# A change to a kernel

A Trainium2 kernel in Tile for eight cores. Each change is traced through the code before it is run; then its result is given, and at the end why.

## The inputs

From the reference program:

~~~python
D_MODEL = 1024
BATCH = 1
SEQ = 512
DEPTH = 2
GRID_W = 64
CTX_LEN = 256
Q_BLOCK = 128
ROPE_BASE = 10000.0
LN_EPS = 1e-6
MLA_HEADS = 6
MLA_NOPE = 64
MLA_ROPE = 32
MLA_V = 64
MLA_Q_RANK = 256
MLA_KV_RANK = 128
DIFF_HEADS = 4
DIFF_DIM = 48
DIFF_V = 2 * DIFF_DIM
HY_CH = 256
HY_ORDER = 2
HY_BANDS = 16
HY_EMB = 1 + 2 * HY_BANDS
HY_FILTER_HIDDEN = 64
HY_TARGET = 1e-2
HY_FAST_DECAY_PCT = 0.3
HY_SLOW_DECAY_PCT = 1.5
HY_MIN_RATE = -math.log(HY_TARGET) / HY_SLOW_DECAY_PCT
HY_MAX_RATE = -math.log(HY_TARGET) / HY_FAST_DECAY_PCT
D_FF = 4 * D_MODEL
N_MOD = 6
D_MIX = MLA_HEADS * MLA_V + DIFF_HEADS * DIFF_V + HY_CH
IN_MLA = MLA_Q_RANK + MLA_KV_RANK + MLA_ROPE
IN_DIFF = 2 * DIFF_HEADS * 2 * DIFF_DIM + DIFF_HEADS * DIFF_V
IN_HY = (HY_ORDER + 1) * HY_CH
D_IN = IN_MLA + IN_DIFF + IN_HY
kernel_name = 'hybrid_mla_diffattn_hyena_dit'
F32 = jnp.float32
~~~

The reference program's inputs, by name, type and shape, before any split over the cores:

~~~text
x: bfloat16 [1, 512, 1024]
c: bfloat16 [1, 1024]
ctx: bfloat16 [1, 256, 1024]
c_ctx: bfloat16 [1024]
w_mod: bfloat16 [2, 1024, 6144]
b_mod: bfloat16 [2, 6144]
w_in: bfloat16 [2, 1024, 2336]
mla_q_norm: bfloat16 [2, 256]
w_q_up: bfloat16 [2, 256, 576]
mla_kv_norm: bfloat16 [2, 128]
w_kv_up: bfloat16 [2, 128, 768]
diff_lambda: bfloat16 [2, 4, 48]
diff_subln: bfloat16 [2, 96]
hy_conv_w: bfloat16 [2, 3, 768]
hy_conv_b: bfloat16 [2, 768]
hy_fw1: bfloat16 [2, 33, 64]
hy_fb1: bfloat16 [2, 64]
hy_fw2: bfloat16 [2, 64, 64]
hy_fb2: bfloat16 [2, 64]
hy_fw3: bfloat16 [2, 64, 1024]
hy_fb3: bfloat16 [2, 1024]
hy_bias: bfloat16 [2, 2, 256]
w_out: bfloat16 [2, 1024, 1024]
b_out: bfloat16 [2, 1024]
ln1_g: bfloat16 [2, 1024]
ln1_b: bfloat16 [2, 1024]
w_ff1: bfloat16 [2, 1024, 4096]
b_ff1: bfloat16 [2, 4096]
w_ff2: bfloat16 [2, 4096, 1024]
b_ff2: bfloat16 [2, 1024]
ln2_g: bfloat16 [2, 1024]
ln2_b: bfloat16 [2, 1024]
~~~

## The kernel

This version passes the check below. Parts that the changes do not touch are left out, as marked.

~~~python
import math
import ml_dtypes
import numpy as np
import concourse.bass as bass
from concourse import mybir
BF = mybir.dt.bfloat16
F32 = mybir.dt.float32
AF = mybir.ActivationFunctionType
AL = mybir.AluOpType
AX = mybir.AxisListType
G8 = [list(range(8))]
ALPHA = 4.0 ** 0.25
EPS = 1e-6
CORES = ("core_a", "core_b", "hbm")
def input_shard_spec():
    return {
        "x": (None, CORES, None),
        "ctx": (None, CORES, None),
        "w_ff1": (None, None, CORES),
        "b_ff1": (None, CORES),
        "w_ff2": (None, CORES, None),
    }
def _bf(a):
    return np.ascontiguousarray(a.astype(np.float32)).astype(ml_dtypes.bfloat16)
def _dft(n):
    t = np.arange(n, dtype=np.float64)
    w = 2.0 * math.pi * (t + 0.5) / (2 * n)
    sh = np.outer(t + 0.5, w)
    un = np.outer(t, w)
    mats = np.stack([np.cos(sh), np.sin(sh), np.cos(un), np.sin(un)])
    return _bf(mats.reshape(4, n // 128, 128, n).transpose(2, 0, 1, 3))
def _tables():
    T = {}
# ... lines 34 to 36 left out
    for l in (512, 256):
        t = np.arange(l, dtype=np.float64)
        ang = (2 * math.pi / l) * t[:, None] * np.arange(1, 17)[None, :]
        emb.append(np.concatenate([(t / l)[:, None], np.cos(ang), np.sin(ang)], -1))
    e = np.concatenate(emb, 0).T
    parts = []
# ... lines 43 to 45 left out
    T["emb"] = np.ascontiguousarray(np.concatenate(parts, 0))
    lo = -math.log(1e-2) / 1.5
    hi = -math.log(1e-2) / 0.3
    rates = np.linspace(lo, hi, 256)
    win = []
    for l in (512, 256):
        t = np.arange(l, dtype=np.float64)
        w = np.exp(-(t / l)[:, None] * rates[None, :])
        wb = w.copy()
        wb[0] = 0.0
# ... lines 56 to 65 left out
    for base in (0, 64):
        for d in range(48):
            half, i, second = d // 24, (d % 24) % 12, (d % 24) >= 12
            ang = pos[half] * inv12[i]
            cs[base + d] = np.cos(ang)
            sn[base + d] = np.sin(ang)
# ... lines 72 to 81 left out
    for r in range(8):
        for tt in range(64):
            for half, p in enumerate((r, tt)):
                ang = p * inv8
                for s2 in range(2):
                    sl = slice(half * 16 + s2 * 8, half * 16 + s2 * 8 + 8)
                    m[tt, r, 0, sl] = np.cos(ang)
                    m[tt, r, 1, sl] = np.sin(ang) * (1.0 if s2 else -1.0)
    m = np.tile(m[:, :, :, None, :], (1, 1, 1, 7, 1)).reshape(96, 8, 448)
# ... lines 91 to 95 left out
def kernel(tc, ins, outs):
    nc = tc.nc
    V, S, P, T = nc.vector, nc.scalar, nc.gpsimd, nc.tensor
    tabs = {k: nc.inline_tensor(v, name="tab_" + k) for k, v in _tables().items()}
    pid = nc.sync.partition_id()
    with (
        tc.sbuf_pool(name="sb", bufs=1) as sb,
        tc.psum_pool(name="pa", bufs=8) as pa,
    ):
# ... lines 105 to 108 left out
        def psum(shape=(128, 512), dt=F32):
            return pa.tile(list(shape), dt, name=unit[0], tag="A")
        def psumb():
            return psum((128, 1024), BF)
        _n = [0]
        def st(shape, dt=BF, name=None, tag=None):
            _n[0] += 1
            nm = name or ("t%d" % _n[0])
            return sb.tile(list(shape), dt, name=nm, tag=tag or nm)
        def mm(out, lhsT, rhs, start, stop):
            lastmm[0] = T.matmul(out, lhsT=lhsT, rhs=rhs, start=start, stop=stop)
        lastmm = [None]
        def gated(load, ins=None):
            first[0] = (ins or lastmm[0]).ins
            load()
            first[0] = None
        first = [None]
        def dma(**kw):
            d = nc.sync.dma_start(**kw)
            if first[0] is not None:
                tc.add_manual_dep(d.ins, first[0].name, mybir.DependencyInfo(mybir.DependencyClass.Sync, mybir.DependencyReason.DATA), reason="paced load")
                first[0] = None
            return d
        def bc(ap, shape):
            return ap.to_broadcast(list(shape))
        XS, CS = slice(0, 64), slice(64, 96)
        SL = (XS, CS)
        TN = (64, 32)
        crow = st([16, 128], name="crow")
        dma(out=crow[0:8, :], in_=ins["c"][0].rearrange("(k p) -> k p", p=128))
        dma(out=crow[8:16, :], in_=ins["c_ctx"][:].rearrange("(k p) -> k p", p=128))
        ident = st([128, 128], name="ident")
        dma(out=ident[:], in_=tabs["ident"][:])
        xtok = st([96, 1024], name="xtok", tag="f_h1")
        dma(out=xtok[0:64, :], in_=ins["x"][0])
        wmv = [ins["w_mod"][l].rearrange("(k p) f -> p k f", p=128) for l in range(2)]
        def load_wm(l, lo, n, tag):
            t = st([128, 8, n], name="wm%d_%d" % (l, lo), tag=tag)
            dma(out=t[:], in_=wmv[l][:, :, bass.ds(pid * n + lo, n)])
            return t
        dma(out=xtok[64:96, :], in_=ins["ctx"][0])
        wmA0 = load_wm(0, 0, 256, "wmA")
        bmrow = st([96, 128], name="bmrow")
        dma(out=bmrow[:], in_=ins["b_mod"][:].rearrange("l (k p) -> (l k) p", p=128))
        emb = st([99, 768], name="emb", tag="hid")
        dma(out=emb[:], in_=tabs["emb"][:])
        fw1b = st([99, 2, 64], name="fw1b")
        for a in range(3):
            dma(out=fw1b[33 * a:33 * a + 33], in_=ins["hy_fw1"][:].rearrange("l k f -> k l f"))
        frow = st([2, 128], name="frow")
        dma(out=frow[0:1, :], in_=ins["hy_fb1"][:].rearrange("l f -> (l f)").unsqueeze(0))
        dma(out=frow[1:2, :], in_=ins["hy_fb2"][:].rearrange("l f -> (l f)").unsqueeze(0))
        W = [K() for _ in range(2)]
        def load_mla_in(l):
            w = W[l]
            w.win = ins["w_in"][l].rearrange("(k p) f -> p k f", p=128)
            w.mla = st([128, 8, 416], name="w_mla")
            dma(out=w.mla[:], in_=w.win[:, :, 0:416])
        def load_mla_up(l):
            w = W[l]
            w.qup = st([128, 2, 576], name="w_qup")
            dma(out=w.qup[:], in_=ins["w_q_up"][l].rearrange("(k p) f -> p k f", p=128))
            w.kvup = st([128, 768], name="w_kvup")
            dma(out=w.kvup[:], in_=ins["w_kv_up"][l])
        wsl = st([128, 8, 304], name="w_sl")
        P.memset(wsl[:, :, 48:64], 0.0)
        def load_sl_h(l):
            w = W[l]
            w.sl = wsl
            for j in range(3):
                dma(out=w.sl[:, :, 112 + 32 * j:144 + 32 * j], in_=w.win[:, :, bass.ds(pid * 32 + 1568 + 256 * j, 32)])
        def load_sl_d(l):
            w = W[l]
            dma(out=w.sl[:, :, 0:48], in_=w.win[:, :, bass.ds(pid * 48 + 416, 48)])
            dma(out=w.sl[:, :, 64:112], in_=w.win[:, :, bass.ds(pid * 48 + 800, 48)])
            dma(out=w.sl[:, :, 208:304], in_=w.win[:, :, bass.ds((pid // 2) * 96 + 1184, 96)])
        load_mla_in(0)
        fw2b = st([128, 64], name="fw2b")
        dma(out=fw2b[:], in_=ins["hy_fw2"][:].rearrange("l k f -> (l k) f"))
        hrow = st([10, 96], name="hrow")
        dma(out=hrow[0:6, :].rearrange("p (j c) -> p j c", j=3),
            in_=ins["hy_conv_w"][:].rearrange("l t (j c) -> (l t) j c", j=3)[:, :, bass.ds(pid * 32, 32)])
        dma(out=hrow[8:10, :].rearrange("p (j c) -> p j c", j=3),
            in_=ins["hy_conv_b"][:].rearrange("l (j c) -> l j c", j=3)[:, :, bass.ds(pid * 32, 32)])
        dma(out=hrow[6:8, :], in_=ins["diff_subln"][:])
        qrow = st([14, 128], name="qrow")
        dma(out=qrow[0:4, :], in_=ins["mla_q_norm"][:].rearrange("l (k p) -> (l k) p", p=128))
        dma(out=qrow[4:6, :], in_=ins["mla_kv_norm"][:])
        dma(out=qrow[6:14, :], in_=ins["b_ff1"][:].rearrange("l (k p) -> (l k) p", p=128))
        load_sl_h(0)
        fw3b = st([128, 4, 32], name="fw3b")
        win = st([128, 6, 2, 32], F32, name="win")
        f3v = ins["hy_fw3"][:].rearrange("l k (o c) -> (l k) o c", o=4)
        fb3b = st([1, 2, 4, 32], name="fb3b")
        hbb = st([1, 2, 2, 32], name="hbb")
        mrope = st([96, 2, 7, 32], name="mrope")
        dcos = st([112, 512], name="dcos")
        dsin = st([112, 512], name="dsin")
        dperm = st([112, 112], name="dperm")
        dik = st([112, 48], name="dik")
        X = K()
        def load_first():
            load_sl_d(0)
            load_mla_up(0)
            dma(out=fw3b[:], in_=f3v[:, :, bass.ds(pid * 32, 32)])
            dma(out=fb3b[:], in_=ins["hy_fb3"][:].rearrange("l (o c) -> l o c", o=4)[:, :, bass.ds(pid * 32, 32)].unsqueeze(0))
            dma(out=hbb[:], in_=ins["hy_bias"][:, :, bass.ds(pid * 32, 32)].unsqueeze(0))
            dma(out=win[:].rearrange("p t d c -> p t (d c)"), in_=tabs["win"][:, :, bass.ds(pid * 64, 64)])
            dma(out=dperm[:], in_=tabs["dperm"][:])
            dma(out=dcos[:], in_=tabs["dcos"][:])
            dma(out=dsin[:], in_=tabs["dsin"][:])
            dma(out=dik[:], in_=tabs["dik"][:])
            dma(out=mrope[:].rearrange("p a b c -> p (a b c)"), in_=tabs["mrope"][:, bass.ds(pid, 1), :].squeeze(1))
            load_dftu()
        def load_dftu():
            X.dftxu = st([128, 2, 4, 512], name="dftxu", tag="w_ff2")
            for a in range(2):
                dma(out=X.dftxu[:, a], in_=tabs["dftx"][:, 2 + a])
        def load_dft():
            X.dftx = st([128, 2, 4, 512], name="dftx")
            for a in range(2):
                dma(out=X.dftx[:, a], in_=tabs["dftx"][:, a])
            X.dftc = st([128, 4, 2, 256], name="dftc")
            dma(out=X.dftc[:], in_=tabs["dftc"][:])
        def load_mod():
            X.lamr = st([128, 2, 4, 48], name="lamr")
            dma(out=X.lamr[:], in_=ins["diff_lambda"][:].partition_broadcast(128))
            X.prow = st([96, 128], name="prow")
            for i, nm in enumerate(["b_out", "ln1_g", "ln1_b", "ln2_g", "ln2_b", "b_ff2"]):
                dma(out=X.prow[16 * i:16 * i + 16, :], in_=ins[nm][:].rearrange("l (k p) -> (l k) p", p=128))
            X.wmB0 = load_wm(0, 2048, 512, "wmB0")
        def load_mod1():
            X.wmA1 = load_wm(1, 0, 256, "wmA")
            X.wmB1 = load_wm(1, 2048, 512, "wmB1")
        def load_out(l):
            w = W[l]
            w.om = st([128, 3, 1024], name="w_om")
            w.od = st([96, 4, 1024], name="w_od")
            w.oh = st([128, 2, 1024], name="w_oh")
            dma(out=w.om[:], in_=ins["w_out"][l][0:384].rearrange("(k p) f -> p k f", p=128))
            for r in range(8):
                dma(out=w.oh[16 * r:16 * r + 16], in_=ins["w_out"][l][768 + 32 * r:800 + 32 * r].rearrange("(j c) f -> c j f", c=16))
            dma(out=w.od[:], in_=ins["w_out"][l][384:768].rearrange("(k p) f -> p k f", p=96))
        def load_ff1(l):
            w = W[l]
            w.ff1 = st([128, 8, 512], name="w_ff1")
            for a in range(2):
                dma(out=w.ff1[:, :, 256 * a:256 * a + 256], in_=ins["w_ff1"][l].rearrange("(k p) f -> p k f", p=128)[:, :, 256 * a:256 * a + 256])
        def load_ff2(l):
            w = W[l]
            w.ff2 = st([128, 4, 1024], name="w_ff2")
            for a in range(2):
                dma(out=w.ff2[:, :, 512 * a:512 * a + 512], in_=ins["w_ff2"][l].rearrange("(k p) f -> p k f", p=128)[:, :, 512 * a:512 * a + 512])
        avg = st([128, 128], name="avg")
        V.memset(avg[:], 1.0 / 1024)
        ones = st([128, 128], name="ones")
        V.memset(ones[:], 1.0)
        zer = st([128, 128], name="zer")
        V.memset(zer[:], 0.0)
        avg96 = st([96, 96], name="avg96")
        V.memset(avg96[:], 1.0 / 96)
        def transpose_to(dst, src, n_in):
            ps = psumb()
            cols = src.shape[1]
            T.transpose(ps[0:cols, 0:n_in], src, ident[0:n_in, 0:n_in])
            V.tensor_copy(out=dst, in_=ps[0:cols, 0:n_in])
        def gather(every, mine):
            with tc.collective(replica_groups=G8, shared_outs=[every], sems=1) as cc:
                inc = cc.remote_dma_broadcast_einops(every, mine, remote_sem=cc.sems[0], repeat="R p f -> S p R f")
                cc.wait_inc(cc.sems[0], inc, acquire=[every])
        def gather_tokens(own, j):
            t = st([128, 8, 8 * TN[j]], tag=("hallx", "hallc")[j])
            with tc.collective(replica_groups=G8, shared_outs=[t[:]], sems=1) as cc:
                inc = cc.remote_dma_broadcast_einops(t[:].rearrange("p k (r t) -> p k r t", r=8), own[:, :, SL[j]], remote_sem=cc.sems[0], repeat="R p k t -> S p k R t")
                cc.wait_inc(cc.sems[0], inc, acquire=[t[:]])
            return t
        sT = st([128, 2, 8], name="sT")
        ps = psumb()
        T.transpose(ps[:, 0:16], crow[:], ident[0:16, 0:16])
        ce = st([128, 16], F32, name="ce")
        S.activation(out=ce[:], in_=ps[:, 0:16], func=AF.Exp, scale=-1.0)
        V.tensor_scalar_add(ce[:], ce[:], 1.0)
        V.reciprocal(out=ce[:], in_=ce[:])
        V.tensor_tensor(out=sT[:].rearrange("p a b -> p (a b)"), in0=ps[:, 0:16], in1=ce[:], op=AL.mult)
        def modpart(wms, bufname):
            ps = psum()
            o = 0
            for wm in wms:
                for m in range(wm.shape[2] // 128):
                    for k in range(8):
                        mm(ps[:, o:o + 2], wm[:, k, 128 * m:128 * m + 128], sT[:, :, k], k == 0, k == 7)
                    o += 2
            mine = st([128, o], F32, name=bufname + "m")
            V.tensor_copy(out=mine[:], in_=ps[:, 0:o])
            every = st([128, 8, o], F32, name=bufname)
            gather(every[:], mine[:])
            return every
        MOD = [st([128, 48, 2], F32, name="MOD%d" % l) for l in range(2)]
        def modfin(l, every, off, lo, n):
            V.tensor_tensor(
                out=MOD[l][:, lo:lo + n, :].rearrange("p (r m) c -> p r m c", r=8),
                in0=every[:, :, off:off + n // 4].rearrange("p r (m c) -> p r m c", c=2),
                in1=bc(bm[:, 48 * l + lo:48 * l + lo + n].rearrange("p (r m) -> p r m", r=8).unsqueeze(3), [128, 8, n // 8, 2]), op=AL.add)
        def f32t(nm, j):
            return st([128, 8, TN[j]], F32, tag="%s%d" % (nm, j))
        def ln_norm(j, y, yb, in_psum=False, split=False):
            N = TN[j]
            yield
            ps = psum()
            for k in range(8):
                mm(ps[:, 0:2 * N], avg[:], yb[:, k].rearrange("p a t -> p (a t)"), k == 0, k == 7)
            msq = st([128, N], F32, tag="ln_msq%d" % j)
            S.activation(out=msq[:], in_=ps[:, 0:N], func=AF.Square)
            var = st([128, N], F32, tag="ln_var%d" % j)
            V.tensor_tensor(out=var[:], in0=ps[:, N:2 * N], in1=msq[:], op=AL.subtract)
            last = V.tensor_scalar(out=var[:], in0=var[:], scalar1=0.0, scalar2=EPS, op0=AL.max, op1=AL.add)
            S.activation(out=var[:], in_=var[:], func=AF.Ln)
            rs = st([128, N], F32, tag="ln_rs%d" % j)
            lnexp[0] = S.activation(out=rs[:], in_=var[:], func=AF.Exp, scale=-0.5)
            mu = ps[:, 0:N]
            if in_psum:
                mu = st([128, N], F32, tag="ln_mu%d" % j)[:]
                S.activation(out=mu, in_=ps[:, 0:N], func=AF.Copy)
            d = f32t("ln_d", j)
            with tc.issue_after(last.ins):
                if in_psum:
                    for a in range(2):
                        V.tensor_tensor(out=d[:, 4 * a:4 * a + 4], in0=y[a], in1=bc(mu.unsqueeze(1), [128, 4, N]), op=AL.subtract)
                else:
                    V.tensor_tensor(out=d[:], in0=y, in1=bc(mu.unsqueeze(1), [128, 8, N]), op=AL.subtract)
            if split:
                yield
            lnlast[0] = V.tensor_tensor(out=d[:], in0=d[:], in1=bc(rs[:].unsqueeze(1), [128, 8, N]), op=AL.mult)
            return d
        lnexp, lnlast = [None], [None]
        def affine(out, n, sc, bi, half=None):
            for k in range(8) if half is None else range(4 * half, 4 * half + 4):
                if k in (1, 5, 7):
                    alast[0] = S.activation(out=out[:, k], in_=n[:, k], func=AF.Identity, scale=sc(k), bias=bi(k))
                else:
                    vlast[0] = V.tensor_scalar(out=out[:, k], in0=n[:, k], scalar1=sc(k), scalar2=bi(k), op0=AL.mult, op1=AL.add)
        alast, vlast = [None], [None]
        def stat_rows(j, y, yb, a):
            sl = slice(4 * a, 4 * a + 4)
            S.activation(out=yb[:, sl, 1, :], in_=y, func=AF.Square)
            V.tensor_copy(out=yb[:, sl, 0, :], in_=y)
        def drain(g):
            while True:
                try:
                    next(g)
                except StopIteration as e:
                    return e.value
        def once(f):
            f()
            yield
        def loads(*fs):
            for f in fs:
                gated(f)
                yield
        def run(gens, order, keep=()):
            for nm in order.split():
                if nm in gens:
                    unit[0] = nm + "_"
                    try:
                        next(gens[nm])
                    except StopIteration:
                        del gens[nm]
            for nm in list(gens):
                if nm not in keep:
                    unit[0] = nm + "_"
                    drain(gens.pop(nm))
        xT = [f32t("xr_a", 0), f32t("xr_a", 1)]
        yb = [st([128, 8, 2, TN[j]], tag="yb%d" % j) for j in range(2)]
        pvs = []
        for j in range(2):
            ps = psumb()
            N = TN[j]
            for k in range(8):
                T.transpose(ps[:, N * k:N * k + N], xtok[SL[j], 128 * k:128 * k + 128], ident[SL[j], SL[j]])
            pvs.append(ps[:, 0:8 * N].rearrange("p (k t) -> p k t", k=8))
            S.activation(out=yb[j][:, :, 1, :], in_=pvs[j], func=AF.Square)
            V.tensor_copy(out=yb[j][:, :, 0, :], in_=pvs[j])
        for j in range(2):
            V.tensor_copy(out=xT[j][:], in_=pvs[j])
        lns = [ln_norm(j, xT[j][:], yb[j], split=True) for j in range(2)]
        for j in range(2):
            next(lns[j])
            next(lns[j])
            if j == 0:
                modA0 = modpart([wmA0], "modA0")
        nrm = [drain(g_) for g_ in lns]
        bm = st([128, 96], F32, name="bm")
        transpose_to(bm[:], bmrow[:], 96)
        modfin(0, modA0, 0, 0, 16)
        def modulate(l, j, n, hown, si):
            affine(hown[:, :, SL[j]], n, lambda k: W[l].S[:, si, k, j:j + 1], lambda k: MOD[l][:, 24 * si + k, j:j + 1])
        def prep_scale(l, si):
            w = W[l]
            if si == 0:
                w.S = st([128, 2, 8, 2], F32, name="S%d" % l)
            V.tensor_scalar_add(w.S[:, si], MOD[l][:, 24 * si + 8:24 * si + 16, :], 1.0)
        prep_scale(0, 0)
        hown = st([128, 8, 96], tag="hown")
        for j in range(2):
            modulate(0, j, nrm[j], hown, 0)
        gated(load_first, vlast[0])
        H = [st([128, 8, 512], tag="hallx"), st([128, 8, 256], tag="hallc")]
        with tc.collective(replica_groups=G8, shared_outs=[H[0][:], H[1][:]], sems=2) as cc:
            incs = [cc.remote_dma_broadcast_einops(H[j][:].rearrange("p k (r t) -> p k r t", r=8), hown[:, :, SL[j]], remote_sem=cc.sems[j], repeat="R p k t -> S p k R t") for j in range(2)]
            for j in range(2):
                cc.wait_inc(cc.sems[j], incs[j], acquire=[H[j][:]])
        ident32 = st([128, 128], F32, name="ident32")
        P.tensor_copy(out=ident32[:], in_=ident[:])
        I2P = 1.0 / (2 * math.pi)
        MAGIC = 12582912.0
        fcol = st([128, 2], F32, name="fcol")
        fsc = st([128, 2], F32, name="fsc")
        qcol = st([128, 14], F32, name="qcol")
        hcol = st([96, 10], F32, name="hcol")
        fw2 = st([128, 128], F32, name="fw2")
        P.memset(fw2[:], 0.0)
        for l in range(2):
            P.tensor_copy(out=fw2[64 * l:64 * l + 64, 64 * l:64 * l + 64], in_=fw2b[64 * l:64 * l + 64, :])
        SF = K()
        FS = ((0, 512), (512, 256))
        def sin_feats():
            transpose_to(fcol[:], frow[:], 2)
            V.tensor_scalar_mul(fsc[:], fcol[:], I2P)
            S.preload_act_table_set("trig_and_small")
            for stg in range(2):
                u = st([128, 768], F32, tag="ckt32")
                nn = st([128, 768], F32, tag="f_nn")
                h = st([128, 768], F32, name="f_h%d" % stg, tag=("f_h1" if stg else "ckt32"))
                for lo, n in FS:
                    sl = slice(lo, lo + n)
                    ps = psum()
                    if stg == 0:
                        mm(ps[:, 0:n], fw1b[:].rearrange("p a b -> p (a b)"), emb[:, sl], True, True)
                    else:
                        mm(ps[:, 0:n], fw2[:], SF.h[:, sl], True, True)
                    S.activation(out=u[:, sl], in_=ps[:, 0:n], func=AF.Identity, scale=I2P, bias=fsc[:, stg:stg + 1])
                    V.tensor_scalar(out=nn[:, sl], in0=u[:, sl], scalar1=MAGIC, scalar2=MAGIC, op0=AL.add, op1=AL.subtract)
                    V.tensor_tensor(out=nn[:, sl], in0=nn[:, sl], in1=u[:, sl], op=AL.subtract)
                if stg == 0:
                    transpose_to(hcol[:], hrow[:], 10)
                    transpose_to(qcol[:], qrow[:], 14)
                yield
                for lo, n in FS:
                    S.activation(out=h[:, lo:lo + n], in_=nn[:, lo:lo + n], func=AF.Sin, scale=-6.283185)
                SF.h = h
                if stg == 0:
                    yield
            S.preload_act_table_set("natural_log_exp_and_others")
        pcol = st([128, 6, 2, 8], F32, name="pcol")
        def prep_mla(l):
            w = W[l]
            w.q2n = st([128, 2, 6, 64], name="w_q2n")
            w.q2r = st([128, 2, 6, 32], name="w_q2r")
# ... lines 467 to 473 left out
            ps = psumb()
            kv = w.kv2[:].rearrange("p (h d) -> p h d", d=128)
            uk_in = st([128, 6, 64], name="uk_in")
            V.tensor_copy(out=uk_in[:], in_=kv[:, :, 0:64])
            for j in range(3):
                T.transpose(ps[:, 128 * j:128 * j + 128], uk_in[:, 2 * j:2 * j + 2, :].rearrange("p a b -> p (a b)"), ident[:])
            V.tensor_copy(out=w.uk[:].rearrange("p a b -> p (a b)"), in_=ps[:, 0:384])
        def prep_hy(l):
            w = W[l]
            li = 0.8 - 0.6 * math.exp(-0.3 * l)
            w.sub = st([96, 1], F32, name="w_sub%d" % l)
            V.tensor_scalar_mul(w.sub[:], hcol[:, 6 + l:7 + l], 1.0 - li)
        def prep_gates(l):
            w = W[l]
            M = MOD[l]
            w.b1 = qcol[:, 6 + 4 * l:10 + 4 * l]
            w.gb = []
            for gi, bi in ((2, 0), (5, 5)):
                g = M[:, 8 * gi:8 * gi + 8, :]
                gbias = st([128, 8, 2], F32, name="gbias%d_%d" % (l, gi))
                V.tensor_tensor(out=gbias[:], in0=g, in1=bc(pcol[:, bi, l, :].unsqueeze(2), [128, 8, 2]), op=AL.mult)
                w.gb.append((g, gbias))
        fw3 = st([128, 128], F32, name="fw3")
        ff3 = st([1, 2, 128], F32, name="ff3")
        def prep_first():
            prep_mla(0)
            yield
            V.tensor_copy(out=fw3[:], in_=fw3b[:].rearrange("p a b -> p (a b)"))
            V.tensor_copy(out=ff3[:].rearrange("p a b -> p (a b)"), in_=fb3b[:].rearrange("p a b c -> p (a b c)"))
            prep_hy(0)
        onef = st([1, 128], F32, name="onef")
        V.memset(onef[:], 1.0)
        on512 = st([1, 128], name="on512")
        V.memset(on512[:], 1.0 / 512)
        on256 = st([1, 128], name="on256")
        V.memset(on256[:], 1.0 / 256)
        def filters(l, nt, base, dft, inv, nm):
            kw = st([128, nt, 2, 2, 32], F32, tag="f_nn")
            for i in range(nt):
                ps = psum()
                mm(ps[:, 0:128], SF.h[64 * l:64 * l + 64, 128 * (base + i):128 * (base + i) + 128], fw3[64 * l:64 * l + 64, :], True, False)
                mm(ps[:, 0:128], onef[:], ff3[:, l, :], False, True)
                V.tensor_tensor(out=kw[:, i], in0=ps[:, 0:128].rearrange("p (o d c) -> p o d c", o=2, d=2),
                                in1=bc(win[:, base + i].unsqueeze(1), [128, 2, 2, 32]), op=AL.mult)
            yield
            ab = st([128, nt, 2, 2, 32], BF, tag="f_ab")
            S.activation(out=ab[:], in_=kw[:], func=AF.Abs)
            sm = st([128, nt, 2, 32], BF, tag="f_s")
            V.tensor_tensor(out=sm[:], in0=kw[:, :, :, 0, :], in1=kw[:, :, :, 1, :], op=AL.add)
            df = st([128, nt, 2, 32], BF, tag="f_d")
            V.tensor_tensor(out=df[:], in0=kw[:, :, :, 0, :], in1=kw[:, :, :, 1, :], op=AL.subtract)
            ps = psum()
            for i in range(nt):
                for d in range(2):
                    mm(ps[:, 0:64], ones[:], ab[:, i, :, d, :], i == 0 and d == 0, i == nt - 1 and d == 1)
            mm(ps[:, 64:128], (on512 if inv == 512 else on256)[:], hbb[:, l].rearrange("p a b -> p (a b)"), True, True)
            rn = st([128, 128], F32, tag="f_rn")
            V.tensor_copy(out=rn[:, 64:128], in_=ps[:, 64:128])
            V.tensor_scalar_mul(rn[:, 0:64], ps[:, 0:64], float(inv))
            V.reciprocal(out=rn[:, 0:64], in_=rn[:, 0:64])
            yield
            dft = dft() if callable(dft) else dft
            KR = st([128, nt, 2, 32], F32, name="KR" + nm)
            KS = st([128, nt, 2, 32], F32, name="KS" + nm)
            for mat, src, dst in ((0, sm, KR), (1, df, KS)):
                ps = psum()
                for f in range(nt):
                    for i in range(nt):
                        mm(ps[:, 64 * f:64 * f + 64], dft[:, mat, i, 128 * f:128 * f + 128], src[:, i].rearrange("p a b -> p (a b)"), i == 0, i == nt - 1)
                V.tensor_tensor(out=dst[:].rearrange("p f o c -> p f (o c)"), in0=ps[:, 0:64 * nt].rearrange("p (f c) -> p f c", c=64),
                                in1=bc(rn[:, 0:64].unsqueeze(1), [128, nt, 64]), op=AL.mult)
            V.tensor_tensor(out=KR[:].rearrange("p f o c -> p f (o c)"), in0=KR[:].rearrange("p f o c -> p f (o c)"),
                            in1=bc(rn[:, 64:128].unsqueeze(1), [128, nt, 64]), op=AL.add)
            KF[nm] = (KR, KS)
            yield
# ... lines 549 to 558 left out
        KF = {}
        def residual(l, gi, j, x):
            xb = f32t("xb", j)
            for k in range(8):
                V.tensor_scalar(out=xb[:, k], in0=x[:, k], scalar1=ALPHA, scalar2=W[l].gb[gi][1][:, k, j:j + 1], op0=AL.mult, op1=AL.add)
            return xb
        def mod_rest():
# ... lines 566 to 575 left out
            for ll in range(2):
                li = 0.8 - 0.6 * math.exp(-0.3 * ll)
                V.tensor_scalar(out=nlam[:, ll:ll + 1], in0=le[:, ll, 1:2], scalar1=le[:, ll, 0:1], scalar2=li, op0=AL.subtract, op1=AL.subtract)
            prep_gates(0)
# ... lines 580 to 582 left out
        R = K()
        R.xb0 = [None, None]
        def mod_next():
            modB1 = modpart([X.wmA1, X.wmB1], "modB1")
            yield
            modfin(1, modB1, 0, 0, 16)
            modfin(1, modB1, 4, 16, 32)
            prep_gates(1)
            prep_scale(1, 0)
            prep_scale(1, 1)
        nlam = st([128, 2], F32, name="nlam")
        R.hown = hown
        def layer(l, gens):
            w = W[l]
            ctxq = l == 0
            NT = 96 if ctxq else 64
            CL = (0, 1) if ctxq else (0,)
            w.io = K()
            def mla_pre(io):
                p1 = psum()
                for k in range(8):
                    mm(p1[0:96, 0:416], R.hown[:, k, :], w.mla[:, k, :], k == 0, k == 7)
                ssq = st([96, 2], F32, tag="m_ssq")
                junk = st([96, 256], BF, tag="m_junk")
# ... lines 607 to 666 left out
                yield
                for half in range(2):
                    pq = psum()
                    for i in range(3):
                        b0 = 64 * half
                        mm(pq[:, 96 * i:96 * i + 96], w.uk[b0:b0 + 64, i, :], qn[b0:b0 + 64, i, :], True, True)
                    pqv = pq[:, 0:288].rearrange("p (a b) -> p a b", b=96)
                    S.activation(out=qaf[:, 0:384].rearrange("p (h t) -> p h t", h=6)[:, half:6:2], in_=pqv[:, :, 0:64], func=AF.Copy)
                    if ctxq:
                        S.activation(out=qaf[:, 384:576].rearrange("p (h t) -> p h t", h=6)[:, half:6:2], in_=pqv[:, :, 64:96], func=AF.Copy)
                io.qaf, io.ckx = qaf, ckx
                yield
# ... lines 679 to 681 left out
            def hyena(nt, dft, nm, to, tn, tg):
# ... lines 683 to 700 left out
                for o in range(2):
                    yield
                    KR, KS = KF[nm]
# ... lines 704 to 768 left out
            def diff_v():
                for i0, i1, src in ((0, 2, 0), (2, 4, 0), (4, 6, 1)):
                    ps = psum()
                    for i in range(i0, i1):
                        c0 = 128 * (i - (4 if i0 == 4 else 0))
                        for k in range(8):
                            mm(ps[:, 96 * (i - i0):96 * (i - i0) + 96], H[src][:, k, c0:c0 + 128], w.sl[:, k, 208:304], k == 0, k == 7)
                    S.activation(out=vt[:, i0:i1].rearrange("p a b -> p (a b)"), in_=ps[:, 0:192], func=AF.Copy)
                    yield
# ... lines 778 to 835 left out
            def mla_att(io):
# ... lines 837 to 846 left out
                def scores(o_, lo, n, klo, kn):
                    mm(o_, qaf[:, lo:lo + n], ckx[:, klo:klo + kn], True, False)
                    mm(o_, qrf[:, lo:lo + n], krx[:, klo:klo + kn], False, True)
# ... lines 850 to 900 left out
                        mm(pz[:, 0:n], ones[:], pTm[:, i, lo:lo + n], a == 0, a == len(kts) - 1)
                    rz = st([128, 384], F32, tag="m_rz")
                    S.activation(out=rz[:, 0:n], in_=pz[:, 0:n], func=AF.Ln)
                    S.activation(out=rz[:, 0:n], in_=rz[:, 0:n], func=AF.Exp, scale=-1.0)
                    yield
                    po = psum()
                    for a, i in enumerate(kts):
                        mm(po[:, 0:n], ckt[:, i, :], pTm[:, i, lo:lo + n], a == 0, a == len(kts) - 1)
                    V.tensor_tensor(out=on[:, :, to:to + tn], in0=po[:, 0:n].rearrange("p (h t) -> p h t", h=6),
                                    in1=rz[:, 0:n].rearrange("p (h t) -> p h t", h=6), op=AL.mult)
                    yield
                ps = psum()
                for h in range(6):
                    b0 = 64 * (h % 2)
                    mm(ps[b0:b0 + 64, 96 * (h // 2):96 * (h // 2) + NT], w.kv2[:, 128 * h + 64:128 * h + 128], on[:, h, 0:NT], True, True)
                om = st([128, 3, 96], BF, tag="o_m")
                V.tensor_copy(out=om[:, :, 0:NT], in_=ps[:, 0:288].rearrange("p (a b) -> p a b", b=96)[:, :, 0:NT])
                io.om = om
                yield
            gens.update({"M": mla_pre(w.io), "Hx": hyena(4, lambda: X.dftx, "x%d" % l, 0, 64, "x"), "Q": diff_qk(), "V": diff_v(),
                         "D": diff_att(), "A": mla_att(w.io)})
            if ctxq:
                gens["Hc"] = hyena(2, lambda: X.dftc, "c0", 64, 32, "c")
                gens["Fx"] = filters(0, 4, 0, X.dftxu, 512, "x0")
                gens["Fc"] = filters(0, 2, 4, lambda: X.dftc[:, 2:4], 256, "c0")
                gens["F"] = filters(1, 4, 0, X.dftxu, 512, "x1")
                gens["G"] = mod_rest()
                gens["L"] = loads(load_dft, load_mod, lambda: load_out(0), lambda: load_ff1(0), lambda: load_ff2(0), load_mod1)
                gens["P"] = prep_first()
                gens["S"] = sin_feats()
                run(gens, "S M S Hx S Q S Hc Q M P L M Q V V V P Fx Fx Fx Fx Hx Q M Hc Fx M Fx Hx Q Fc Fc M Hx L Fc Q M Fc Hx Hc D A D A Hx Hc D A D A Hx Hc D A L "
                    "D A Hc D G A D Hc D A F D A F D F G D F D F D F D L A D A D A D D D D D L A A A A A L A A A A A")
            else:
                gens["L"] = loads(lambda: load_ff1(1), lambda: load_ff2(1))
                run(gens, "Hx Q E1 V Hx E1 V E1 Hx M M Q Hx V M Q Hx Q M Q Hx D M D Hx M D M D D D D L A D A D A D A D A D A D A A D A D D D A")
            om = w.io.om
            od = st([96, 4, 96], BF, tag="o_d")
            def diff_combine(j):
                N, tl = TN[j], SL[j]
                dd = st([96, 4, N], F32, tag="o_dd%d" % j)
                V.scalar_tensor_tensor(out=dd[:], in0=orecv[:, 1:8:2, tl], scalar=nlam[0:96, l:l + 1], in1=orecv[:, 0:8:2, tl], op0=AL.mult, op1=AL.add)
                dsq = st([96, 4, N], BF, tag="o_dsq%d" % j)
                S.activation(out=dsq[:], in_=dd[:], func=AF.Square)
                yield
                ps = psum()
                mm(ps[0:96, 0:4 * N], avg96[:], dsq[:].rearrange("p a b -> p (a b)"), True, True)
                rr = st([96, 4 * N], F32, tag="o_rr%d" % j)
                V.tensor_scalar_add(rr[:], ps[0:96, 0:4 * N], EPS)
                S.activation(out=rr[:], in_=rr[:], func=AF.Ln)
                S.activation(out=rr[:], in_=rr[:], func=AF.Exp, scale=-0.5)
                V.scalar_tensor_tensor(out=od[:, :, tl], in0=dd[:], scalar=w.sub[:, 0:1], in1=rr[:].rearrange("p (a b) -> p a b", a=4), op0=AL.mult, op1=AL.mult)
            def post_norm(j, y, yb, gi):
                n = yield from ln_norm(j, y, yb, gi == 1)
                x = f32t(("xr_b", "xr_a")[gi], j)
                yb = st([128, 8, 2, TN[j]], tag="yb%d" % j)
                for a in range(2):
                    affine(x, n, lambda k: pcol[:, 1 + 2 * gi, l, k:k + 1], lambda k: pcol[:, 2 + 2 * gi, l, k:k + 1], half=a)
                    stat_rows(j, x[:, 4 * a:4 * a + 4, :], yb, a)
                return x, yb
            h2 = st([128, 8, 96], tag="h2")
            hall2 = {}
            xbs = {}
            def out_proj(j):
                N, tl = TN[j], SL[j]
                xb = R.xb0[j]
                g = w.gb[0][0]
# ... lines 967 to 987 left out
                n2 = yield from ln_norm(j, x1[:], yb)
                modulate(l, j, n2, h2, 1)
                hall2[j] = gather_tokens(h2, j)
                xbs[j] = residual(l, 1, j, x1)
# ... lines 992 to 994 left out
            if l == 0:
                gens["N"] = mod_next()
                gens["B"] = once(lambda: prep_hy(1))
                run(gens, "C0 X0 C0 X0 X0 X0", keep=("X1", "C1", "N", "B"))
            else:
                run(gens, "C0 X0 C0 X0")
            hid = st([128, 4, 768], BF, tag="hid")
            fsegs = [(0, 512), (512, 256)]
            if l == 0:
                R.hown = st([128, 8, 96], tag="hown")
            ffp = {}
            def ffn_up(j):
                lo, n = fsegs[j]
                for m in range(4):
                    ps = psum()
                    for k in range(8):
                        mm(ps[:, 0:n], w.ff1[:, k, 128 * m:128 * m + 128], hall2[j][:, k, :], k == 0, k == 7)
                    rl = st([128, 512], BF, tag=("d_t1", "d_t2")[m % 2])
                    S.activation(out=rl[:, 0:n], in_=ps[:, 0:n], func=AF.Relu, bias=w.b1[:, m:m + 1])
                    V.tensor_tensor(out=hid[:, m, lo:lo + n], in0=rl[:, 0:n], in1=rl[:, 0:n], op=AL.mult)
                    yield
            def ffn_down(j):
                lo, n = fsegs[j]
                N = TN[j]
# ... lines 1019 to 1040 left out
            def ffn_end(j):
                N = TN[j]
# ... lines 1043 to 1054 left out
                if l == 0:
                    x2, yb = yield from post_norm(j, yv, yb, 1)
                    n2 = yield from ln_norm(j, x2[:], yb)
                    modulate(1, j, n2, R.hown, 0)
                    H[j] = gather_tokens(R.hown, j)
                    R.xb0[j] = residual(1, 0, j, x2)
                    yield
# ... lines 1062 to 1064 left out
            def finish(n1):
                xo = st([128, 8, 64], tag="h2")
                otok, oall = [], []
                for a in range(2):
                    affine(xo, n1, lambda k: pcol[:, 3, l, k:k + 1], lambda k: pcol[:, 4, l, k:k + 1], half=a)
                    ps = psumb()
                    for k in range(4):
# ... lines 1072 to 1085 left out
            if l == 0:
                gens["P"] = once(lambda: prep_mla(1))
                gens["L"] = loads(lambda: (load_mla_in(1), load_mla_up(1)), lambda: (load_sl_h(1), load_sl_d(1)), lambda: load_out(1))
                run(gens, "C1 X1 C1 N U0 X1 U0 X1 U0 X1 U0 L X1 W0 W0 W0 W0 N L W0 W0 W0 W0 E0 U1 B U1 U1 E0 U1 E0 W1 W1 W1 E0 W1 W1 L W1 W1 W1 E0 E1 P E0 E1", keep=("E1",))
            else:
                run(gens, "U0 U0 U0 U0 U0 W0 W0 W0 W0 W0 W0 W0 W0 W0 E0")
            return gens
        layer(1, layer(0, {}))
        pe_order.__exit__(None, None, None)
~~~

## The check

Each version is built for the chip and then run in the instruction-level simulator with its race detector on. The run must end, and the outputs must be finite and agree with the reference within bounds. A version can fail by a data race, a semaphore race, a deadlock, NaN or inf, wrong values, a read of memory that it has not written, or a refusal by the build. The simulator fills memory that was never written with NaN and refuses most reads of bytes that still belong to an earlier tile. Tile gives a tile its slot at its first write; tiles of one tag take their slots in the order in which the code first writes them, while other ready work may be reordered; a deadlock over slots is found when the kernel is built.

## Change 1, to the kernel above

~~~diff
--- before.py
+++ after.py
@@ -182,20 +182,21 @@
             dma(out=w.sl[:, :, 0:48], in_=w.win[:, :, bass.ds(pid * 48 + 416, 48)])
             dma(out=w.sl[:, :, 64:112], in_=w.win[:, :, bass.ds(pid * 48 + 800, 48)])
             dma(out=w.sl[:, :, 208:304], in_=w.win[:, :, bass.ds((pid // 2) * 96 + 1184, 96)])
-        load_mla_in(0)
         fw2b = st([128, 64], name="fw2b")
-        dma(out=fw2b[:], in_=ins["hy_fw2"][:].rearrange("l k f -> (l k) f"))
         hrow = st([10, 96], name="hrow")
-        dma(out=hrow[0:6, :].rearrange("p (j c) -> p j c", j=3),
-            in_=ins["hy_conv_w"][:].rearrange("l t (j c) -> (l t) j c", j=3)[:, :, bass.ds(pid * 32, 32)])
-        dma(out=hrow[8:10, :].rearrange("p (j c) -> p j c", j=3),
-            in_=ins["hy_conv_b"][:].rearrange("l (j c) -> l j c", j=3)[:, :, bass.ds(pid * 32, 32)])
-        dma(out=hrow[6:8, :], in_=ins["diff_subln"][:])
         qrow = st([14, 128], name="qrow")
-        dma(out=qrow[0:4, :], in_=ins["mla_q_norm"][:].rearrange("l (k p) -> (l k) p", p=128))
-        dma(out=qrow[4:6, :], in_=ins["mla_kv_norm"][:])
-        dma(out=qrow[6:14, :], in_=ins["b_ff1"][:].rearrange("l (k p) -> (l k) p", p=128))
-        load_sl_h(0)
+        def load_second():
+            load_mla_in(0)
+            dma(out=fw2b[:], in_=ins["hy_fw2"][:].rearrange("l k f -> (l k) f"))
+            dma(out=hrow[0:6, :].rearrange("p (j c) -> p j c", j=3),
+                in_=ins["hy_conv_w"][:].rearrange("l t (j c) -> (l t) j c", j=3)[:, :, bass.ds(pid * 32, 32)])
+            dma(out=hrow[8:10, :].rearrange("p (j c) -> p j c", j=3),
+                in_=ins["hy_conv_b"][:].rearrange("l (j c) -> l j c", j=3)[:, :, bass.ds(pid * 32, 32)])
+            dma(out=hrow[6:8, :], in_=ins["diff_subln"][:])
+            dma(out=qrow[0:4, :], in_=ins["mla_q_norm"][:].rearrange("l (k p) -> (l k) p", p=128))
+            dma(out=qrow[4:6, :], in_=ins["mla_kv_norm"][:])
+            dma(out=qrow[6:14, :], in_=ins["b_ff1"][:].rearrange("l (k p) -> (l k) p", p=128))
+            load_sl_h(0)
         fw3b = st([128, 4, 32], name="fw3b")
         win = st([128, 6, 2, 32], F32, name="win")
         f3v = ins["hy_fw3"][:].rearrange("l k (o c) -> (l k) o c", o=4)
@@ -265,6 +266,12 @@
         V.memset(ones[:], 1.0)
         zer = st([128, 128], name="zer")
         V.memset(zer[:], 0.0)
+        onef = st([1, 128], F32, name="onef")
+        V.memset(onef[:], 1.0)
+        on512 = st([1, 128], name="on512")
+        V.memset(on512[:], 1.0 / 512)
+        on256 = st([1, 128], name="on256")
+        V.memset(on256[:], 1.0 / 256)
         avg96 = st([96, 96], name="avg96")
         V.memset(avg96[:], 1.0 / 96)
         def transpose_to(dst, src, n_in):
@@ -290,6 +297,7 @@
         V.tensor_scalar_add(ce[:], ce[:], 1.0)
         V.reciprocal(out=ce[:], in_=ce[:])
         V.tensor_tensor(out=sT[:].rearrange("p a b -> p (a b)"), in0=ps[:, 0:16], in1=ce[:], op=AL.mult)
+        mcopy = [None]
         def modpart(wms, bufname):
             ps = psum()
             o = 0
@@ -299,7 +307,7 @@
                         mm(ps[:, o:o + 2], wm[:, k, 128 * m:128 * m + 128], sT[:, :, k], k == 0, k == 7)
                     o += 2
             mine = st([128, o], F32, name=bufname + "m")
-            V.tensor_copy(out=mine[:], in_=ps[:, 0:o])
+            mcopy[0] = V.tensor_copy(out=mine[:], in_=ps[:, 0:o])
             every = st([128, 8, o], F32, name=bufname)
             gather(every[:], mine[:])
             return every
@@ -330,6 +338,8 @@
                 mu = st([128, N], F32, tag="ln_mu%d" % j)[:]
                 S.activation(out=mu, in_=ps[:, 0:N], func=AF.Copy)
             d = f32t("ln_d", j)
+            if split:
+                yield
             with tc.issue_after(last.ins):
                 if in_psum:
                     for a in range(2):
@@ -341,9 +351,9 @@
             lnlast[0] = V.tensor_tensor(out=d[:], in0=d[:], in1=bc(rs[:].unsqueeze(1), [128, 8, N]), op=AL.mult)
             return d
         lnexp, lnlast = [None], [None]
-        def affine(out, n, sc, bi, half=None):
+        def affine(out, n, sc, bi, half=None, onact=(1, 5, 7)):
             for k in range(8) if half is None else range(4 * half, 4 * half + 4):
-                if k in (1, 5, 7):
+                if k in onact:
                     alast[0] = S.activation(out=out[:, k], in_=n[:, k], func=AF.Identity, scale=sc(k), bias=bi(k))
                 else:
                     vlast[0] = V.tensor_scalar(out=out[:, k], in0=n[:, k], scalar1=sc(k), scalar2=bi(k), op0=AL.mult, op1=AL.add)
@@ -396,12 +406,19 @@
             next(lns[j])
             if j == 0:
                 modA0 = modpart([wmA0], "modA0")
+                gated(load_second, mcopy[0])
+            next(lns[j])
         nrm = [drain(g_) for g_ in lns]
         bm = st([128, 96], F32, name="bm")
         transpose_to(bm[:], bmrow[:], 96)
+        I2P = 1.0 / (2 * math.pi)
+        fcol = st([128, 2], F32, name="fcol")
+        fsc = st([128, 2], F32, name="fsc")
+        transpose_to(fcol[:], frow[:], 2)
+        V.tensor_scalar_mul(fsc[:], fcol[:], I2P)
         modfin(0, modA0, 0, 0, 16)
-        def modulate(l, j, n, hown, si):
-            affine(hown[:, :, SL[j]], n, lambda k: W[l].S[:, si, k, j:j + 1], lambda k: MOD[l][:, 24 * si + k, j:j + 1])
+        def modulate(l, j, n, hown, si, **kw):
+            affine(hown[:, :, SL[j]], n, lambda k: W[l].S[:, si, k, j:j + 1], lambda k: MOD[l][:, 24 * si + k, j:j + 1], **kw)
         def prep_scale(l, si):
             w = W[l]
             if si == 0:
@@ -410,7 +427,7 @@
         prep_scale(0, 0)
         hown = st([128, 8, 96], tag="hown")
         for j in range(2):
-            modulate(0, j, nrm[j], hown, 0)
+            modulate(0, j, nrm[j], hown, 0, onact=((1, 5, 7), ())[j])
         gated(load_first, vlast[0])
         H = [st([128, 8, 512], tag="hallx"), st([128, 8, 256], tag="hallc")]
         with tc.collective(replica_groups=G8, shared_outs=[H[0][:], H[1][:]], sems=2) as cc:
@@ -419,10 +436,7 @@
                 cc.wait_inc(cc.sems[j], incs[j], acquire=[H[j][:]])
         ident32 = st([128, 128], F32, name="ident32")
         P.tensor_copy(out=ident32[:], in_=ident[:])
-        I2P = 1.0 / (2 * math.pi)
         MAGIC = 12582912.0
-        fcol = st([128, 2], F32, name="fcol")
-        fsc = st([128, 2], F32, name="fsc")
         qcol = st([128, 14], F32, name="qcol")
         hcol = st([96, 10], F32, name="hcol")
         fw2 = st([128, 128], F32, name="fw2")
@@ -432,8 +446,6 @@
         SF = K()
         FS = ((0, 512), (512, 256))
         def sin_feats():
-            transpose_to(fcol[:], frow[:], 2)
-            V.tensor_scalar_mul(fsc[:], fcol[:], I2P)
             S.preload_act_table_set("trig_and_small")
             for stg in range(2):
                 u = st([128, 768], F32, tag="ckt32")
@@ -501,12 +513,6 @@
             V.tensor_copy(out=fw3[:], in_=fw3b[:].rearrange("p a b -> p (a b)"))
             V.tensor_copy(out=ff3[:].rearrange("p a b -> p (a b)"), in_=fb3b[:].rearrange("p a b c -> p (a b c)"))
             prep_hy(0)
-        onef = st([1, 128], F32, name="onef")
-        V.memset(onef[:], 1.0)
-        on512 = st([1, 128], name="on512")
-        V.memset(on512[:], 1.0 / 512)
-        on256 = st([1, 128], name="on256")
-        V.memset(on256[:], 1.0 / 256)
         def filters(l, nt, base, dft, inv, nm):
             kw = st([128, nt, 2, 2, 32], F32, tag="f_nn")
             for i in range(nt):
@@ -928,7 +934,7 @@
                 gens["L"] = loads(load_dft, load_mod, lambda: load_out(0), lambda: load_ff1(0), lambda: load_ff2(0), load_mod1)
                 gens["P"] = prep_first()
                 gens["S"] = sin_feats()
-                run(gens, "S M S Hx S Q S Hc Q M P L M Q V V V P Fx Fx Fx Fx Hx Q M Hc Fx M Fx Hx Q Fc Fc M Hx L Fc Q M Fc Hx Hc D A D A Hx Hc D A D A Hx Hc D A L "
+                run(gens, "S M S Hx S Q S Hc Q L V V V M P P M Q Fx Fx Fx Hx Q M Hc Fx M Fx Hx Q Fc Fc M Hx L Fc Q M Fc Hx Hc D A D A Hx Hc D A D A Hx Hc D A L "
                     "D A Hc D G A D Hc D A F D A F D F G D F D F D F D L A D A D A D D D D D L A A A A A L A A A A A")
             else:
                 gens["L"] = loads(lambda: load_ff1(1), lambda: load_ff2(1))
~~~

### Trace

1. The diff, hunk by hunk.
 - `load_second()` now wraps `load_mla_in(0)`, the `fw2b`, `hrow`, `qrow` loads and `load_sl_h(0)`; the three tiles are still declared outside it.
 - `onef`, `on512`, `on256` and their memsets move up beside `zer`.
 - `mcopy` records the PSUM copy in `modpart`.
 - `ln_norm` gains a second `if split: yield`, before the subtraction.
 - `affine` gains `onact`, and `modulate` passes it on through `**kw`.
 - The start-up loop calls `gated(load_second, mcopy[0])` at j = 0 and a third `next(lns[j])`.
 - `I2P`, `fcol`, `fsc`, the `frow` transpose and the scaling move ahead of `modfin(0, ...)`.
 - The j = 1 `modulate` uses `onact=()`.
 - The layer-0 order string moves L, V V V and the second P, and drops one Fx.

2. Names and first reads of `load_second`. The call sits in the start-up loop, after the definitions of `gated`, `load_mla_in`, `load_sl_h`, `wsl` and `mcopy`. `load_mla_in(0)` sets `w.win`, which `load_sl_h(0)` reads at the end of the same function, and which `load_sl_d(0)` reads in `load_first`, called later. First readers: `fw2b` by `P.tensor_copy(out=fw2[...])` after the H gather; `hrow` and `qrow` by transposes in `sin_feats`; `w.mla` in `mla_pre`; the `wsl` columns in later generators. Every one is traced after the call, so Tile sees write before read. The three `hrow` DMAs cover rows 0-5, 8-9 and 6-7: all 10 rows. The `qrow` DMAs cover 0-3, 4-5 and 6-13: all 14. Nothing is left unwritten.

3. Can the new gate hang the sync queue? The first DMA of `load_second` gets a Sync dependency on `mcopy[0]`, and DMAs behind it on `nc.sync` queue up. `mcopy` needs the `modpart` matmuls, which read `wmA0` and `sT`; `sT` comes from `crow` and `ident`. All of those DMAs stand earlier in the code (`crow`, `ident`, `wmA0`). The layernorm matmuls in front need `xtok` and `avg`: both `xtok` loads are earlier, and `avg` is a memset. `bmrow`, `emb`, `fw1b` and `frow` are also earlier. The copy therefore never needs a gated DMA. `load_first` waits on `vlast[0]`, which needs `MOD`, `bm` and the gathered `modA0`; neither depends on `load_second`. No cycle exists, and `first[0]` is consumed by the `w_mla` DMA.

4. The `ln_norm` yield count. With `split=True` the stops are: the opening yield; the new one after `d = f32t(...)`; the old one after the subtraction; then the return. For j = 0: next reaches stop 1, next runs statistics to stop 2, `modpart` and `load_second` are traced, next subtracts to stop 3. For j = 1 the same happens without `modpart`. `drain` then runs the multiply, and receives `d` through `e.value`. Three nexts against three yields leaves no premature StopIteration. Other printed callers omit `split`, so they see only the opening yield.

5. Does the longer life of `mu = ps[:, 0:N]` harm PSUM? For j = 0 the statistics bank stays live across `modpart`. Up to the `frow` transpose, the banks that can be live together are the two `pvs` tiles, two statistics tiles, the `modpart` tile, the `bm` tile and the `frow` tile: 7 of `bufs=8`. Each drains through a V or S read which waits on nothing needing a further bank. Every `psum()` call gives its own bank, so a V read of `mu` and the `modpart` matmuls do not share one; the Trainium skill names the bank and quadrant as the collision unit. `issue_after(last.ins)` still points to the earlier `tensor_scalar`, so its edge runs forward.

6. The moved `fcol` block. `transpose_to(fcol[:], frow[:], 2)` gives `ps[0:128, 0:2]` from a [2,128] bf16 source, the same shapes as before. `frow` rows 0 and 1 are loaded earlier, `ident` too. An even count of two 2-byte elements fills one whole word, which suits the pairwise word write the Trainium skill describes for narrow transposes. `fsc` is read in `sin_feats` as bias, later. `I2P` is defined before its use at the new place, and `MAGIC` stays before `sin_feats`.

7. `affine` with `onact=()`. For j = 1, `k in ()` is always false, so all eight k go to `V.tensor_scalar` with [128,1] scalars from `S` and `MOD`, fp32 SBUF input, bf16 SBUF output: the form already used for k = 0. The formula is the same, scale times input plus bias. `vlast[0]` becomes j = 1, k = 7. For j = 0, k = 1, 5, 7 remain on ScalarE. Eight k are written for each j, over token columns 0-63 and 64-95, so `hown` is complete.

8. The order string, P and M. Old prefix: two M, then P, then the third M. New: M at the second place, M again after V V V, then `P P`, then the third M. The M count before `prep_mla(0)` is 2 in both. The second P copies `fw3`, `ff3` and calls `prep_hy(0)`, which reads `hcol`, filled in the first S step; four S have run (three yields, then the end). It then ends and P is deleted. The first Fx, which reads `fw3`, comes after, with `SF.h` final. `prep_mla` and `mla_pre` are partly left out, but their mutual order is unchanged.

9. V and L earlier. V reads `H`, gathered before, and `w.sl[..., 208:304]`, loaded in `load_first`; it writes `vt` for `diff_att`. Where `vt` is declared is not printed. L now runs `load_dft` after the second Q, gated on `lastmm[0]`, a matmul already traced whose weights come from earlier DMAs. `dftx` and `dftc` are the first tiles written under their tags, so no slot wait arises. The load comes before every printed use of `X.dftx`, at least as early as before.

10. One Fx fewer before Hx: is `KF["x0"]` set? In the printed filter: the first next makes `kw`, the second makes `sm`, `df`, `rn`, the third makes `KR`, `KS`, sets `KF[nm]` and yields. Three Fx precede the Hx, so the lookup finds it. The remaining Fx entries end the generator. Tag `f_nn` sees sin's two tiles first, then `kw`, as before.

11. Moved constants. `onef`, `on512` and `on256` are memset once under the same names before any filter matmul; no space is added anywhere.

12. Weighing. No printed place gives a fault. The riskiest new access is the set of delayed `load_second` DMAs behind `mcopy[0]`, closed by `wmA0`, `crow` and `frow` being issued ahead of them and all readers being traced later. The remaining doubt lies in unprinted `vt` and M tags. The forecast is a pass.

Verdict before the run: it passes the check (chance of passing: 90 in 100).

### Result

The version passed the check.

## Why change 1 passed

A near version read memory that it had not written, or went out of bounds:

~~~text
concourse.bass_interp.WorkerFailure: Worker process crashed during simulation: 1 (exit code 1), 2 (exit code 1), 3 (exit code 1), 4 (exit code 1), 5 (exit code 1), 6 (exit code 1), 7 (exit code 1), 8 (exit code 1)
Worker 1 raised RuntimeError: Attempt to read data for sbuf tensor fw3_335 (id: 68) accessed memory that's uninitialized
(The other workers' errors are in this exception's `raised`, and on stderr.)
~~~

From that version to this one:

~~~diff
--- before.py
+++ after.py
@@ -935,5 +935,5 @@
                 gens["P"] = prep_first()
                 gens["S"] = sin_feats()
-                run(gens, "S M S Hx S Q S Hc Q L V V V M P M Q Fx P Fx Fx Fx Hx Q M Hc Fx M Fx Hx Q Fc Fc M Hx L Fc Q M Fc Hx Hc D A D A Hx Hc D A D A Hx Hc D A L "
+                run(gens, "S M S Hx S Q S Hc Q L V V V M P P M Q Fx Fx Fx Hx Q M Hc Fx M Fx Hx Q Fc Fc M Hx L Fc Q M Fc Hx Hc D A D A Hx Hc D A D A Hx Hc D A L "
                     "D A Hc D G A D Hc D A F D A F D F G D F D F D F D L A D A D A D D D D D L A A A A A L A A A A A")
             else:
~~~

The place most easily broken is the new order string, because `fw3` has a single writer in the printed code: `V.tensor_copy(out=fw3[:], in_=fw3b[:]...)`, which stands after the only `yield` of `prep_first()` and so runs at the second P. Its first reader is the first step of `filters`, `mm(ps[:, 0:128], SF.h[...], fw3[64 * l:64 * l + 64, :], True, False)`, run by the first Fx. In the passing string, `M P P M Q Fx Fx Fx`, both P steps come before any Fx, so the write is traced before the read. In the kernel before the change the second P also came before the first Fx, there with no step between them.

The near version reads `M P M Q Fx P Fx Fx Fx`: one Fx falls between the two P steps. Its message names `fw3_335` as uninitialized memory, which is exactly that tile; on the printed lines `ff3` would have been read unwritten too (not run further). Tile derives dependencies from accesses in traced order, so a read placed before the write gains no wait on it. The rule that memory must be written before it is read comes from the check's text and the message.

The delayed loads of `load_second` close as well: their readers are traced later, and `wmA0`, which feeds the gating copy, is loaded earlier.

On a chip. No chip run of this version is shown, and a pass in the simulator leaves that open.

The trace in hindsight. The forecast was right. Step 8 decided it: it puts the second P, which writes `fw3`, before the first Fx, which reads it. Step 12 ranked the `load_second` gate as the riskiest access, while the near version broke at the Fx and P order that step 8 had closed. Step 10's "The remaining Fx entries end the generator" rests partly on left-out lines after the printed `yield`; step 9 left open where `vt` is declared, and step 8 left the bodies of `mla_pre` and `prep_mla` unseen. The pass settles those doubts for this simulator run only. Recounts hold: three yields against three `next` calls in start-up, seven PSUM tiles of eight up to the `frow` transpose, four S steps.

To carry over. When an order string of generator steps is rearranged, find for each tile the step that first writes it and check that every reader's step comes later in the string, counting yields.
